# A change to a kernel

A Trainium2 kernel in Tile for eight cores. Each change is traced through the code before it is run; then its result is given, and at the end why.

## The inputs

From the reference program:

~~~python
D_MODEL = 1024
BATCH = 1
SEQ = 1024
DEPTH = 1
GRID_W = 64
CTX_LEN = 256
N_MIXERS = 2
N_MOD = 6
NORM_EPS = 1e-6
NA_HEADS = 16
NA_HEAD_DIM = D_MODEL // NA_HEADS
NA_WIN_H = 8
NA_WIN_W = 16
HY_FILTER_WIDTH = 64
HY_EMB_DIM = 33
HY_BANDS = (HY_EMB_DIM - 1) // 2
HY_SHORT_WIDTH = 3
HY_DECAY_TARGET = 1e-2
HY_SHORT_DECAY_PCT = 0.3
HY_LONG_DECAY_PCT = 1.5
D_FF = 2816
FFN_CONV_WIDTH = 3
kernel_name = 'hybrid_na_hyena_diffusion_block'
~~~

The reference program's inputs, by name, type and shape, before any split over the cores:

~~~text
x: bfloat16 [1, 1024, 1024]
c: bfloat16 [1, 1024]
ctx: bfloat16 [1, 256, 1024]
c_ctx: bfloat16 [1024]
l0_w_mod: bfloat16 [1024, 6144]
l0_b_mod: bfloat16 [6144]
l0_norm1: bfloat16 [1024]
l0_norm2: bfloat16 [1024]
l0_na_w_qkv: bfloat16 [1024, 3072]
l0_na_q_gain: bfloat16 [64]
l0_na_k_gain: bfloat16 [64]
l0_na_rpb: bfloat16 [16, 15, 31]
l0_na_w_o: bfloat16 [1024, 1024]
l0_ffn_w_up: bfloat16 [1024, 5632]
l0_ffn_conv_w: bfloat16 [3, 2816]
l0_ffn_conv_b: bfloat16 [2816]
l0_ffn_w_down: bfloat16 [2816, 1024]
l1_w_mod: bfloat16 [1024, 6144]
l1_b_mod: bfloat16 [6144]
l1_norm1: bfloat16 [1024]
l1_norm2: bfloat16 [1024]
l1_hy_w_in: bfloat16 [1024, 3072]
l1_hy_b_in: bfloat16 [3072]
l1_hy_short_w: bfloat16 [3, 3072]
l1_hy_short_b: bfloat16 [3072]
l1_hy_f_w1: bfloat16 [33, 64]
l1_hy_f_b1: bfloat16 [64]
l1_hy_f_w2: bfloat16 [64, 64]
l1_hy_f_b2: bfloat16 [64]
l1_hy_f_w3: bfloat16 [64, 64]
l1_hy_f_b3: bfloat16 [64]
l1_hy_f_wout: bfloat16 [64, 2048]
l1_hy_f_freq: bfloat16 [64]
l1_hy_d_bias: bfloat16 [1024]
l1_hy_w_out: bfloat16 [1024, 1024]
l1_hy_b_out: bfloat16 [1024]
l1_ffn_w_up: bfloat16 [1024, 5632]
l1_ffn_conv_w: bfloat16 [3, 2816]
l1_ffn_conv_b: bfloat16 [2816]
l1_ffn_w_down: bfloat16 [2816, 1024]
~~~

## The kernel

This version passes the check below. Lines that stand in the diff are not repeated here, as marked.

~~~python
# ... lines 1 to 6 stand in the diff
H16 = mybir.dt.float16
ALU = mybir.AluOpType
AF = mybir.ActivationFunctionType
AX = mybir.AxisListType
ET = mybir.EngineType
G8 = [list(range(8))]
CORES = ("core_a", "core_b", "hbm")
D = 1024
KC0 = [0, 8, 24, 40]
NKC = [23, 31, 31, 24]
KR0 = [0, 4]
NKR = [11, 12]
MSK = {0: 0, 1: 1, 2: 1, 3: 2}
NEG = 1.0e30
EPS = 1e-6
def input_shard_spec():
    return {
        "l0_na_rpb": (CORES, None, None),
        "l0_ffn_conv_w": (None, CORES),
        "l0_ffn_conv_b": (CORES,),
    }
def _masks():
    m = np.zeros((128, 6, 12 * 31), np.float32)
    for g in range(2):
        for q3, j in ((0, 0), (1, 1), (2, 3)):
            nk, nc_ = NKR[g], NKC[j]
            for p in range(128):
                qr = 8 * g + 7 - p // 16
                qc = 16 * j + 15 - p % 16
                r0 = min(max(qr - 4, 0), 8)
                c0 = min(max(qc - 8, 0), 48)
                kr = KR0[g] + np.arange(nk)
                kc = KC0[j] + np.arange(nc_)
                ok = ((kr >= r0) & (kr < r0 + 8))[:, None] & ((kc >= c0) & (kc < c0 + 16))[None, :]
                m[p, g * 3 + q3, : nk * nc_] = np.where(ok, 0.0, NEG).reshape(-1)
    return m.astype(ml_dtypes.bfloat16)
def kernel(tc, ins, outs):
    nc = tc.nc
    import contextlib
    with contextlib.ExitStack() as es:
        cp = es.enter_context(tc.tile_pool(name="const", bufs=1))
        wp = es.enter_context(tc.tile_pool(name="work", bufs=2))
# ... lines 49 to 54 stand in the diff
        def tp_tile():
            return pp.tile([128, 1024], H16, tag="tp", name="tp")
        def s_tile():
            return pp.tile([128, 1024], F32, tag="S", name="S")
        DEP = mybir.DependencyInfo(mybir.DependencyClass.Sync, mybir.DependencyReason.DATA)
        def after(inst, other):
            tc.add_manual_dep(inst.ins, other.ins.name, DEP, reason="prefetch order")
        crow = T([16, 128], BF, "crow")
        identb_d = nc.inline_tensor(np.eye(128).astype(ml_dtypes.bfloat16), name="ident_b")
        identb = T([128, 128], BF, "identb")
        nc.scalar.dma_start(out=crow[0:8, :], in_=ins["c"][0].rearrange("(a b) -> a b", b=128))
        nc.scalar.dma_start(out=crow[8:16, :], in_=ins["c_ctx"][:].rearrange("(a b) -> a b", b=128))
        nc.scalar.dma_start(out=identb[:], in_=identb_d[:])
        wm1 = T([128, 8, 256], BF, "wm1", "wm1")
        nc.sync.dma_start(
            out=wm1[:], in_=ins["l0_w_mod"].rearrange("(k p) f -> p k f", p=128)[:, :, bass.ds(pid * 256, 256)]
        )
        bm1 = T([1, 256], BF, "bm1")
        nc.sync.dma_start(out=bm1[:], in_=ins["l0_b_mod"][bass.ds(pid * 256, 256)].unsqueeze(0))
        vec = T([16, 128], BF, "vec")
        nc.sync.dma_start(out=vec[0:8, :], in_=ins["l0_norm1"][:].rearrange("(a b) -> a b", b=128))
        nc.sync.dma_start(out=vec[8:16, :], in_=ins["l0_norm2"][:].rearrange("(a b) -> a b", b=128))
        xin = T([128, 10, D], BF, "xin", "xin")
        xsrc = ins["x"][0].rearrange("(t p) d -> p t d", p=128)
        for t in range(0, 4, 2):
            nc.sync.dma_start(out=xin[:, t:t + 2, :], in_=xsrc[:, t:t + 2, :])
        wqkv = T([128, 8, 384], BF, "wqkv", "wqkv")
        wq_src = ins["l0_na_w_qkv"].rearrange("(k p) f -> p k f", p=128)
        def load_w(i):
            nc.sync.dma_start(out=wqkv[:, :, i * 128:(i + 1) * 128], in_=wq_src[:, :, bass.ds(pid * 128 + i * 1024, 128)])
        load_w(2)
        for t in range(4, 8, 2):
            nc.sync.dma_start(out=xin[:, t:t + 2, :], in_=xsrc[:, t:t + 2, :])
        idf_d = nc.inline_tensor(np.concatenate([np.eye(128), np.eye(128)[::-1]], axis=1).astype(np.float16), name="ident_h")
        idf = T([128, 256], H16, "idf")
        nc.sync.dma_start(out=idf[:], in_=idf_d[:])
        ident, flip = idf[:, 0:128], idf[:, 128:256]
        load_w(0)
        load_w(1)
        gk = T([2, 128], BF, "gk")
        for i, nm in enumerate(("l0_na_q_gain", "l0_na_k_gain")):
            nc.sync.dma_start(out=gk[i:i + 1, :].rearrange("o (h d) -> o h d", h=2),
                              in_=ins[nm][:].unsqueeze(0).unsqueeze(0).broadcast_to([1, 2, 64]))
        nc.sync.dma_start(out=xin[:, 8:10, :], in_=ins["ctx"][0].rearrange("(t p) d -> p t d", p=128))
        mk_d = nc.inline_tensor(_masks(), name="na_masks")
        mk = T([128, 6, 372], BF, "mk")
        nc.sync.dma_start(out=mk[:], in_=mk_d[:])
        cvr = T([4, 352], BF, "cvr")
        nc.sync.dma_start(out=cvr[0:3, :], in_=ins["l0_ffn_conv_w"][:, :])
        nc.sync.dma_start(out=cvr[3:4, :], in_=ins["l0_ffn_conv_b"][:].unsqueeze(0))
        identf_d = nc.inline_tensor(np.eye(64).astype(np.float32), name="ident_f")
        identf = T([64, 64], F32, "identf")
# ... lines 107 to 112 stand in the diff
        NPAD = 155
        tab = nc.dram_tensor("rpb_tab", [1, 1240], BF)
        nc.gpsimd.dma_start(out=zt[0:1, NPAD:NPAD + 930], in_=ins["l0_na_rpb"].rearrange("h a b -> (h a b)").unsqueeze(0))
        nc.gpsimd.dma_start(out=tab[:, :], in_=zt[:])
        TL = 520
        Tall = T([128, 2, TL], BF, "Tall")
        for h in range(2):
            nc.gpsimd.dma_start(
                out=Tall[:, h, :],
                in_=bass.AP(tensor=tab, offset=NPAD + h * 465 - 132, ap=[[31, 8], [1, 16], [1, TL]]),
            )
        ones = T([128, 1], BF, "ones")
        nc.vector.memset(ones[:], 1.0)
        mhalf = T([128, 1], F32, "mhalf")
        nc.vector.memset(mhalf[:], -0.5)
        epsc = T([128, 1], F32, "epsc")
        nc.vector.memset(epsc[:], EPS)
        onesr = T([1, 2], BF, "onesr")
        nc.vector.memset(onesr[:], 1.0)
        vsb = T([128, 8, 2, 65], H16, "vsb")
        nc.vector.memset(vsb[:], 1.0)
        vctx = T([128, 2, 2, 65], H16, "vctx")
        nc.vector.memset(vctx[:], 1.0)
        Bt = {}
        for g in range(2):
            for q3, j in ((0, 0), (1, 1), (2, 3)):
                for h in range(2):
                    Bt[g, q3, h] = T([128, 256 + NKR[g] * NKC[j]], BF, f"B{g}{q3}{h}")
                    nc.vector.memset(Bt[g, q3, h][:, 0:256], 0.0)
        def rsqrt(out, in_, n):
            nc.scalar.activation(out, in_, AF.Ln, bias=epsc[:, 0:1], scale=1.0 / n)
            nc.scalar.activation(out, out, AF.Exp, scale=-0.5)
        wm2 = T([128, 8, 512], BF, "wm2", "wm2")
        bm2 = T([1, 512], BF, "bm2")
        xo = T([128, D], BF, "xo")
        for i in range(2):
            nc.sync.dma_start(out=wm2[:, 4 * i:4 * i + 4, :], in_=ins["l0_w_mod"].rearrange("(k p) f -> p k f", p=128)[:, 4 * i:4 * i + 4, bass.ds(pid * 512 + 2048, 512)])
        nc.sync.dma_start(out=bm2[:], in_=ins["l0_b_mod"][bass.ds(pid * 512 + 2048, 512)].unsqueeze(0))
        for hf in range(2):
            nc.sync.dma_start(out=xo[hf * 64:(hf + 1) * 64, :], in_=ins["x"][0, bass.ds(pid * 64 + hf * 512, 64), :])
        vps = pp.tile([128, 64], BF, tag="tp", name="vps")
        nc.tensor.transpose(vps[:, 0:16], crow[:], identb[0:16, 0:16])
        craw = T([128, 16], F32, "craw")
        nc.vector.tensor_copy(craw[:], vps[:, 0:16])
        ce = T([128, 16], F32, "ce")
        nc.scalar.activation(ce[:], craw[:], AF.Exp, scale=-1.0)
        nc.vector.tensor_scalar(ce[:], ce[:], 1.0, None, ALU.add)
        nc.vector.reciprocal(ce[:], ce[:])
        sc = T([128, 8, 2], H16, "sc")
        nc.vector.tensor_tensor(sc[:].rearrange("p k c -> p c k"), craw[:].rearrange("p (c k) -> p c k", c=2),
                                ce[:].rearrange("p (c k) -> p c k", c=2), ALU.mult)
        mps = mm_tile()
        for ch in range(2):
            o = mps[:, ch * 2:ch * 2 + 2]
            for k in range(8):
                nc.tensor.matmul(o, wm1[:, k, ch * 128:(ch + 1) * 128], sc[:, k, :], start=(k == 0), stop=False)
            nc.tensor.matmul(o, bm1[0:1, ch * 128:(ch + 1) * 128], onesr[:], start=False, stop=True)
        m1 = T([128, 4], F32, "m1")
        nc.vector.tensor_copy(m1[:], mps[:, 0:4])
        m1all = T([128, 8, 4], F32, "m1all")
        with tc.collective(replica_groups=G8, shared_outs=[m1all[:]], sems=1) as cc:
            (rs,) = cc.sems
            n = cc.remote_dma_broadcast_einops(m1all[:], m1[:], remote_sem=rs, repeat="R p f -> S p R f")
            cc.wait_inc(rs, n, acquire=[m1all[:]])
# ... lines 177 to 192 stand in the diff
        nc.vector.tensor_copy(vecT[:], vps2[:, 0:16])
        N1, N2 = vecT[:, 0:8], vecT[:, 8:16]
        A1 = T([128, 8, 2], F32, "A1")
        SH1 = T([128, 8, 2], H16, "SH1")
        nc.vector.tensor_scalar(A1[:].rearrange("p k c -> p (k c)"), m1all[:, 4:8, :].rearrange("p r f -> p (r f)"), 1.0, None, ALU.add)
        nc.vector.tensor_tensor(A1[:], A1[:], N1.unsqueeze(2).broadcast_to([128, 8, 2]), ALU.mult)
        nc.vector.tensor_copy(SH1[:].rearrange("p k c -> p (k c)"), m1all[:, 0:4, :].rearrange("p r f -> p (r f)"))
        wx = T([128, 8, 384], H16, "wx")
        wc = T([128, 8, 256], H16, "wc")
        for k in range(8):
            nc.vector.tensor_scalar(wx[:, k, 256:384], wqkv[:, k, 256:384], A1[:, k, 0:1], None, ALU.mult)
        brow = [T([128, 384], F32, "brow0"), T([128, 256], F32, "brow1")]
        bcol = T([128, 6], H16, "bcol")
        def bias_cols(chunks):
            ps = mm_tile()
            for i in chunks:
                for k in range(8):
                    nc.tensor.matmul(ps[:, 2 * i:2 * i + 2], wqkv[:, k, i * 128:(i + 1) * 128], SH1[:, k, :], start=(k == 0), stop=(k == 7))
            lo, hi = 2 * chunks[0], 2 * chunks[-1] + 2
            nc.vector.tensor_copy(bcol[:, lo:hi], ps[:, lo:hi])
        def bias_row(c, chunks):
            ps = mm_tile()
            for i in chunks:
                nc.tensor.matmul(ps[:, i * 128:(i + 1) * 128], bcol[:, 2 * i + c:2 * i + c + 1].broadcast_to([128, 128]), ident, start=True, stop=True)
            lo, hi = 128 * chunks[0], 128 * chunks[-1] + 128
            d = 128 * c
# ... lines 219 to 234 stand in the diff
        vs4 = vsb[:].rearrange("p (i e) h d -> p i e (h d)", e=2)
        for j in range(4):
            for u in range(2):
                for e in range(2):
# ... lines 239 to 244 stand in the diff
            n = 128 if i < 2 else 96
            nc.tensor.transpose(gp[0:n, 2 + 4 * i:6 + 4 * i], cvr[:, i * 128:i * 128 + n], identb[0:4, 0:4])
        gT32 = T([128, 14], F32, "gT32")
        nc.vector.memset(gT32[:], 0.0)
        nc.vector.tensor_copy(gT32[:, 0:10], gp[:, 0:10])
        nc.vector.tensor_copy(gT32[0:96, 10:14], gp[0:96, 10:14])
        qkg = T([128, 1], F32, "qkg")
        nc.vector.tensor_tensor(qkg[:], gT32[:, 0:1], gT32[:, 1:2], ALU.mult)
# ... lines 253 to 264 stand in the diff
            off = 132 + (KR0[g] - 8 * g) * 31 + (KC0[j] - 16 * j)
# ... lines 266 to 309 stand in the diff
        wup = T([128, 8, 2, 352], BF, "wup")
        wu_src = ins["l0_ffn_w_up"].rearrange("(k p) f -> p k f", p=128)
        for i in range(2):
            for kk in range(0, 8, 4):
                after(nc.sync.dma_start(out=wup[:, kk:kk + 4, i, :], in_=wu_src[:, kk:kk + 4, bass.ds(pid * 352 + i * 2816, 352)]), last_qk[2])
        wdA = T([128, 3, 3, D], BF, "wdA", "big1")
        wdB = T([128, 3, 3, D], BF, "wdB")
        wdC = T([128, 3, D], BF, "wdC", "wqkv")
        wdD = T([128, 3, D], BF, "wdD")
        wdn = [wdB[:, 0], wdB[:, 1], wdB[:, 2], wdD[:], wdA[:, 0], wdA[:, 1], wdA[:, 2], wdC[:]]
        def load_wdn(s, dep):
            after(nc.sync.dma_start(out=wdn[s][:, 0:2, :], in_=ins["l0_ffn_w_down"][s * 352:s * 352 + 256, :].rearrange("(t p) f -> p t f", p=128)), dep)
            after(nc.sync.dma_start(out=wdn[s][0:96, 2, :], in_=ins["l0_ffn_w_down"][s * 352 + 256:s * 352 + 352, :]), dep)
        for s in range(3):
            load_wdn(s, last_qk[8])
        mps = mm_tile()
        for ch in range(4):
            o = mps[:, ch * 2:ch * 2 + 2]
            for k in range(8):
                nc.tensor.matmul(o, wm2[:, k, ch * 128:(ch + 1) * 128], sc[:, k, :], start=(k == 0), stop=False)
            nc.tensor.matmul(o, bm2[0:1, ch * 128:(ch + 1) * 128], onesr[:], start=False, stop=True)
        m2 = T([128, 4], F32, "m2")
        nc.vector.tensor_copy(m2[:], mps[:, 0:8].rearrange("p (a b) -> p a b", b=2)[:, :, 0])
        m2all = T([128, 32], F32, "m2all")
        with tc.collective(replica_groups=G8, shared_outs=[m2all[:]], sems=1) as cc:
            (rs,) = cc.sems
            n = cc.remote_dma_broadcast_einops(m2all[:].rearrange("p (r f) -> p r f", r=8), m2[:], remote_sem=rs, repeat="R p f -> S p R f")
            cc.wait_inc(rs, n, acquire=[m2all[:]])
        A2 = T([128, 8], F32, "A2")
        nc.vector.tensor_scalar(A2[:], m2all[:, 16:24], 1.0, None, ALU.add)
        nc.vector.tensor_tensor(A2[:], A2[:], N2, ALU.mult)
        G1, SH2, G2 = m2all[:, 0:8], m2all[:, 8:16], m2all[:, 24:32]
        xoT = T([128, 8, 128], BF, "xoT")
        tpb = pp.tile([128, 1024], BF, tag="tp", name="tpb")
        for k in range(8):
            nc.tensor.transpose(tpb[:, k * 128:(k + 1) * 128], xo[:, k * 128:(k + 1) * 128], identb[:])
        nc.vector.tensor_copy(xoT[:], tpb[:].rearrange("p (k r) -> p k r", k=8))
# ... lines 347 to 409 stand in the diff
                n = cc.remote_dma_broadcast_einops(oTr[g][:], oTs[g][:], remote_sem=rs, rearrange="R P S F -> S P R F")
                cc.wait_inc(rs, n, acquire=[oTr[g][:]])
        x1T = [T([128, 8, 64], F32, f"x1T{g}") for g in range(2)]
# ... lines 413 to 439 stand in the diff
                n = cc.remote_dma_broadcast_einops(h2all[g], h2[g][:].rearrange("p k r -> p (k r)"), remote_sem=rs, repeat="R p f -> S p R f")
                cc.wait_inc(rs, n, acquire=[h2all[g]])
        gT = [T([128, 3, 512], BF, f"gT{g}", ("mk", "gT1")[g]) for g in range(2)]
        gTr = [T([128, 8, 3, 64], BF, f"gTr{g}", f"wm{g + 1}") for g in range(2)]
        edge = T([128, 3, 4], F32, "edge")
# ... lines 445 to 480 stand in the diff
            e2 = wp.tile([128, 3], F32, tag="e2", name="e2")
            nc.scalar.activation(e2[:], e[:], AF.Gelu)
            nc.vector.tensor_tensor(gT[0][:, :, 511], e2[:], edge[:, :, 1], ALU.mult)
        def exchange_g(g):
            with tc.collective(replica_groups=G8, shared_outs=[gTr[g][:]], sems=1) as cc:
                (rs,) = cc.sems
                n = cc.remote_dma_broadcast_einops(gTr[g][:], gT[g][:].rearrange("p t (s f) -> p t s f", s=8), remote_sem=rs,
                                                   rearrange="R P t S F -> S P R t F")
# ... lines 489 to 532 stand in the diff
~~~

## The check

Each version is built for the chip and then run in the instruction-level simulator with its race detector on. The run must end, and the outputs must be finite and agree with the reference within bounds. A version can fail by a data race, a semaphore race, a deadlock, NaN or inf, wrong values, a read of memory that it has not written, or a refusal by the build. The simulator fills memory that was never written with NaN and refuses most reads of bytes that still belong to an earlier tile. Tile gives a tile its slot at its first write; tiles of one tag take their slots in the order in which the code first writes them, while other ready work may be reordered; a deadlock over slots is found when the kernel is built.

## Change 1, to the kernel above

~~~diff
--- before.py
+++ after.py
@@ -1,6 +1,6 @@
 import numpy as np
 import ml_dtypes
-from concourse import mybir
+from concourse import act_sets, mybir
 import concourse.bass as bass
 F32 = mybir.dt.float32
 BF = mybir.dt.bfloat16
@@ -49,6 +49,7 @@
         pp = es.enter_context(tc.tile_pool(name="psum", bufs=2, space=bass.MemoryType.PSUM))
         def T(shape, dt, name, tag=None):
             return cp.tile(shape, dt, name=name, tag=tag or name)
+        es.enter_context(tc.manual_schedule(engines={ET.PE, ET.Activation, ET.DVE, ET.SP, ET.Pool}))
         pid = nc.sync.partition_id()
         def mm_tile():
             return pp.tile([128, 512], F32, tag="mm", name="mm")
@@ -107,6 +108,7 @@
         nc.sync.dma_start(out=identf[:], in_=identf_d[:])
         warm = T([128, 1], F32, "warm")
         nc.vector.memset(warm[:], 1.0)
+        nc.scalar.add_instruction(mybir.InstLoadActFuncSet(name=nc.get_next_instruction_name(), act_func_set_id=[a.name for a in act_sets.SETS].index("natural_log_exp_and_others"), engine=ET.Activation, ins=[], outs=[]))
         nc.scalar.activation(warm[:], warm[:], AF.Ln)
         zt = T([1, 1240], BF, "zt")
         nc.vector.memset(zt[:], 0.0)
@@ -177,16 +179,20 @@
         xT = T([128, 8, 1280], BF, "xT", "big1")
         ss = T([128, 10], F32, "ss")
         rstd = T([128, 10], F32, "rstd")
-        for t in range(10):
+        def x_tile(t):
             tp = pp.tile([128, 1024], BF, tag="tp", name="tpx")
             for k in range(8):
                 nc.tensor.transpose(tp[:, k * 128:(k + 1) * 128], xin[:, t, k * 128:(k + 1) * 128], identb[:])
             nc.vector.tensor_copy(xT[:, :, t * 128:(t + 1) * 128], tp[:].rearrange("p (k r) -> p k r", k=8))
+        def x_stat(t):
             junk = wp.tile([128, D], BF, tag="w2", name="junk", bufs=4)
             nc.scalar.activation(junk[:], xin[:, t, :], AF.Square, accum_out=ss[:, t:t + 1])
-            if t in (3, 7, 9):
-                t0 = {3: 0, 7: 4, 9: 8}[t]
-                rsqrt(rstd[:, t0:t + 1], ss[:, t0:t + 1], D)
+        def x_rstd(t0, t1):
+            rsqrt(rstd[:, t0:t1], ss[:, t0:t1], D)
+        for t in range(4):
+            x_tile(t)
+            x_stat(t)
+        x_rstd(0, 4)
         vps2 = pp.tile([128, 64], BF, tag="tp", name="vps2")
         nc.tensor.transpose(vps2[:, 0:16], vec[0:16, :], identb[0:16, 0:16])
         vecT = T([128, 16], F32, "vecT")
@@ -219,16 +225,26 @@
             nc.vector.tensor_copy(brow[c][:, lo - d:hi - d], ps[:, lo:hi])
         bias_cols([2])
         bias_row(0, [2])
-        for t in range(8):
+        def scale_qk(w, t, c, lo):
+            if t % 2 == 0:
+                nc.vector.tensor_scalar(w[:, t, 0:256], wqkv[:, t, lo:lo + 256], A1[:, t, c:c + 1], None, ALU.mult)
+            else:
+                nc.scalar.activation(w[:, t, 0:256], wqkv[:, t, lo:lo + 256], AF.Identity, scale=A1[:, t, c:c + 1])
+        def v_tile(t):
             ps = mm_tile()
             for k in range(8):
                 nc.tensor.matmul(ps[:, 0:128], xT[:, k, t * 128:(t + 1) * 128], wx[:, k, 256:384], start=(k == 0), stop=(k == 7))
             nc.vector.scalar_tensor_tensor(vsb[:, t, :, 0:64], ps[:, 0:128].rearrange("p (h d) -> p h d", h=2), rstd[:, t:t + 1],
                                            brow[0][:, 256:384].rearrange("p (h d) -> p h d", h=2), ALU.mult, ALU.add)
-            if t % 2 == 0:
-                nc.vector.tensor_scalar(wx[:, t, 0:256], wqkv[:, t, 0:256], A1[:, t, 0:1], None, ALU.mult)
-            else:
-                nc.scalar.activation(wx[:, t, 0:256], wqkv[:, t, 0:256], AF.Identity, scale=A1[:, t, 0:1])
+        for t in range(4):
+            x_tile(t + 4)
+            x_stat(t + 4)
+            v_tile(t)
+        x_rstd(4, 8)
+        for t in range(4, 8):
+            v_tile(t)
+        for t in range(8):
+            scale_qk(wx, t, 0, 0)
         bias_cols([0, 1])
         bias_row(0, [0, 1])
         V2 = T([128, 4, 4, 130], H16, "V2")
@@ -239,6 +255,60 @@
                     d0 = (e * 2 + u) * NKC[j]
                     nc.sync.dma_start(out=V2[d0:d0 + NKC[j], :, j, :],
                                       in_=vs4[u * 64 + KC0[j]:u * 64 + KC0[j] + NKC[j], :, e, :])
+        qT = T([128, 2, 4, 8, 16], H16, "qT")
+        kT = T([128, 1280], H16, "kT")
+        ssq = T([128, 10, 4], F32, "ssq")
+        rq = T([128, 10, 4], F32, "rq")
+        last_qk = {}
+        qps = {}
+        def qk_a(t):
+            ps = mm_tile()
+            ctx = t >= 8
+            ns = 2 if ctx else 4
+            ncol = ns * 64
+            w = wc if ctx else wx
+            for k in range(8):
+                nc.tensor.matmul(ps[:, 0:256], xT[:, k, t * 128:(t + 1) * 128], w[:, k, 0:256], start=(k == 0), stop=(k == 7))
+            qp = wp.tile([128, 256], F32, tag="qp", name="qp", bufs=4)
+            qps[t] = qp
+            nc.vector.scalar_tensor_tensor(qp[:, 0:ncol], ps[:, 0:ncol], rstd[:, t:t + 1], brow[1 if ctx else 0][:, 0:ncol], ALU.mult, ALU.add)
+            if ctx:
+                nc.vector.scalar_tensor_tensor(vctx[:, t - 8, :, 0:64], ps[:, 128:256].rearrange("p (h d) -> p h d", h=2), rstd[:, t:t + 1],
+                                               brow[1][:, 128:256].rearrange("p (h d) -> p h d", h=2), ALU.mult, ALU.add)
+            sq = wp.tile([128, 256], F32, tag="sq", name="sq", bufs=2)
+            nc.scalar.activation(sq[:, 0:ncol], qp[:, 0:ncol], AF.Square)
+            return sq
+        def qk_b(t, sq):
+            ns = 2 if t >= 8 else 4
+            nc.vector.tensor_reduce(ssq[:, t, 0:ns], sq[:, 0:ns * 64].rearrange("p (s d) -> p s d", d=64), AX.X, ALU.add)
+            rsqrt(rq[:, t, 0:ns], ssq[:, t, 0:ns], 64)
+        def qk_c(t):
+            ctx = t >= 8
+            ns = 2 if ctx else 4
+            ncol = ns * 64
+            qp = qps[t]
+            qk = wp.tile([128, 256], H16, tag="qk", name="qk")
+            nc.vector.tensor_tensor(qk[:, 0:ncol].rearrange("p (s d) -> p s d", d=64), qp[:, 0:ncol].rearrange("p (s d) -> p s d", d=64),
+                                    rq[:, t, 0:ns].unsqueeze(2).broadcast_to([128, ns, 64]), ALU.mult)
+            tp = tp_tile()
+            if not ctx:
+                nc.tensor.transpose(tp[:, 0:128], qk[:, 0:128], flip)
+                nc.tensor.transpose(tp[:, 128:256], qk[:, 128:256], ident)
+                u0 = 6 - (2 * t) % 8
+                nc.scalar.activation(qT[:, t // 4, :, u0:u0 + 2, :].rearrange("p j u v -> p u j v"),
+                                     tp[:, 0:128].rearrange("p (u j v) -> p u j v", u=2, j=4), AF.Identity, scale=qkg[:, 0:1])
+                last_qk[t] = nc.scalar.copy(kT[:, t * 128:(t + 1) * 128], tp[:, 128:256])
+            else:
+                nc.tensor.transpose(tp[:, 0:128], qk[:, 0:128], ident)
+                last_qk[t] = nc.scalar.copy(kT[:, t * 128:(t + 1) * 128], tp[:, 0:128])
+        def prep_ctx():
+            for t in (8, 9):
+                x_tile(t)
+                x_stat(t)
+            x_rstd(8, 10)
+            for t in range(8):
+                scale_qk(wc, t, 1, 128)
+            bias_row(1, [1, 2])
         gp = pp.tile([128, 64], BF, tag="tp", name="gp")
         nc.tensor.transpose(gp[:, 0:2], gk[:], identb[0:2, 0:2])
         for i in range(3):
@@ -253,12 +323,6 @@
         nc.vector.tensor_scalar(qkg[:], qkg[:], -0.125, None, ALU.mult)
         CW = gT32[:, 2:14].rearrange("p (t w) -> p t w", w=4)
         CB = CW[:, :, 3]
-        for k in range(8):
-            if k % 2 == 0:
-                nc.vector.tensor_scalar(wc[:, k, :], wqkv[:, k, 128:384], A1[:, k, 1:2], None, ALU.mult)
-            else:
-                nc.scalar.activation(wc[:, k, :], wqkv[:, k, 128:384], AF.Identity, scale=A1[:, k, 1:2])
-        bias_row(1, [1, 2])
         for (g, q3, h), b in Bt.items():
             j = (0, 1, 3)[q3]
             n = NKR[g] * NKC[j]
@@ -266,44 +330,17 @@
             src = Tall[:, h, off:off + NKR[g] * 31].rearrange("p (a b) -> p a b", b=31)[:, :, 0:NKC[j]]
             nc.gpsimd.tensor_tensor(b[:, 256:256 + n].rearrange("p (a b) -> p a b", b=NKC[j]),
                                     mk[:, g * 3 + q3, 0:n].rearrange("p (a b) -> p a b", b=NKC[j]), src, ALU.subtract)
-        qT = T([128, 2, 4, 8, 16], H16, "qT")
-        kT = T([128, 1280], H16, "kT")
-        ssq = T([128, 10, 4], F32, "ssq")
-        rq = T([128, 10, 4], F32, "rq")
-        last_qk = {}
-        def qk_tile(t):
-            ps = mm_tile()
-            ctx = t >= 8
-            ns = 2 if ctx else 4
-            ncol = ns * 64
-            w = wc if ctx else wx
-            for k in range(8):
-                nc.tensor.matmul(ps[:, 0:256], xT[:, k, t * 128:(t + 1) * 128], w[:, k, 0:256], start=(k == 0), stop=(k == 7))
-            qp = wp.tile([128, 256], F32, tag="qp", name="qp")
-            nc.vector.scalar_tensor_tensor(qp[:, 0:ncol], ps[:, 0:ncol], rstd[:, t:t + 1], brow[1 if ctx else 0][:, 0:ncol], ALU.mult, ALU.add)
-            if ctx:
-                nc.vector.scalar_tensor_tensor(vctx[:, t - 8, :, 0:64], ps[:, 128:256].rearrange("p (h d) -> p h d", h=2), rstd[:, t:t + 1],
-                                               brow[1][:, 128:256].rearrange("p (h d) -> p h d", h=2), ALU.mult, ALU.add)
-            sq = wp.tile([128, 256], F32, tag="sq", name="sq")
-            nc.scalar.activation(sq[:, 0:ncol], qp[:, 0:ncol], AF.Square)
-            nc.vector.tensor_reduce(ssq[:, t, 0:ns], sq[:, 0:ncol].rearrange("p (s d) -> p s d", d=64), AX.X, ALU.add)
-            rsqrt(rq[:, t, 0:ns], ssq[:, t, 0:ns], 64)
-            qk = wp.tile([128, 256], H16, tag="qk", name="qk")
-            nc.vector.tensor_tensor(qk[:, 0:ncol].rearrange("p (s d) -> p s d", d=64), qp[:, 0:ncol].rearrange("p (s d) -> p s d", d=64),
-                                    rq[:, t, 0:ns].unsqueeze(2).broadcast_to([128, ns, 64]), ALU.mult)
-            tp = tp_tile()
-            if not ctx:
-                nc.tensor.transpose(tp[:, 0:128], qk[:, 0:128], flip[:])
-                nc.tensor.transpose(tp[:, 128:256], qk[:, 128:256], ident[:])
-                u0 = 6 - (2 * t) % 8
-                nc.scalar.activation(qT[:, t // 4, :, u0:u0 + 2, :].rearrange("p j u v -> p u j v"),
-                                     tp[:, 0:128].rearrange("p (u j v) -> p u j v", u=2, j=4), AF.Identity, scale=qkg[:, 0:1])
-                last_qk[t] = nc.scalar.copy(kT[:, t * 128:(t + 1) * 128], tp[:, 128:256])
-            else:
-                nc.tensor.transpose(tp[:, 0:128], qk[:, 0:128], ident[:])
-                last_qk[t] = nc.scalar.copy(kT[:, t * 128:(t + 1) * 128], tp[:, 0:128])
-        for t in (0, 1, 2, 8, 9, 3, 4, 5):
-            qk_tile(t)
+        order = (0, 1, 2, 3, 4, 5, 8, 9, 6, 7)
+        sqs = {}
+        for i in range(len(order) + 3):
+            if i == 2:
+                prep_ctx()
+            if i < len(order):
+                sqs[order[i]] = qk_a(order[i])
+            if 1 <= i < len(order) + 1:
+                qk_b(order[i - 1], sqs[order[i - 1]])
+            if i >= 3:
+                qk_c(order[i - 3])
         wo = T([128, 8, D], BF, "wo", "wo")
         for i in range(4):
             after(nc.sync.dma_start(out=wo[:, 2 * i:2 * i + 2, :], in_=ins["l0_na_w_o"].rearrange("(k p) f -> p k f", p=128)[:, 2 * i:2 * i + 2, :]), last_qk[0])
@@ -347,63 +384,68 @@
         kT3 = kT[:, 0:1024].rearrange("p (r c) -> p r c", c=64)
         oTs = [T([128, 8, 64], H16, f"oTs{g}") for g in range(2)]
         oTr = [T([128, 8, 64], H16, f"oTr{g}") for g in range(2)]
-        def attn(g, j):
-            q3 = MSK[j]
+        units = [(g, j, h) for g in range(2) for j in range(4) for h in range(2)]
+        st = {}
+        def geo(u):
+            g, j, h = units[u]
             nr, ncl = NKR[g], NKC[j]
             n = 256 + nr * ncl
             nb0 = min(nr, 256 // ncl)
             off = 256 - nb0 * ncl
-            S = [s_tile(), s_tile()]
-            for piece in range(3):
-                for h in range(2):
-                    hp = slice(64 * h, 64 * h + 64)
-                    lhs = qT[hp, g, 3 - j, :, :].rearrange("p u v -> p (u v)")
-                    if piece == 0:
-                        rhs, o = kT[hp, 1024:1280], S[h][:, off:off + 256]
-                    elif piece == 1:
-                        rhs = kT3[hp, KR0[g]:KR0[g] + nb0, KC0[j]:KC0[j] + ncl]
-                        o = S[h][:, off + 256:512]
-                    else:
-                        if nr == nb0:
-                            continue
-                        rhs = kT3[hp, KR0[g] + nb0:KR0[g] + nr, KC0[j]:KC0[j] + ncl]
-                        o = S[h][:, 512:512 + (nr - nb0) * ncl]
-                    nc.tensor.matmul(o, lhs, rhs, start=True, stop=True)
-            ops = mm_tile()
-            for h in range(2):
-                sb = wp.tile([128, 640], F32, tag="sb", name="sb", bufs=3)
-                mx = wp.tile([128, 1], F32, tag="mx", name="mx", bufs=4)
-                nc.vector.tensor_tensor_reduce(sb[:, 0:n], S[h][:, off:off + n], Bt[g, q3, h][:], 1.0, 3.0e38, ALU.add, ALU.min, mx[:])
-                P = wp.tile([128, 640], H16, tag="P", name="P", bufs=3)
-                nc.scalar.activation(P[:, 0:n], sb[:, 0:n], AF.Exp, bias=mx[:, 0:1], scale=-1.0)
-                tp = tp_tile()
-                chunks = [(0, 128), (128, 128)]
-                for i in range(3):
-                    w = min(4, nr - 4 * i) * ncl
-                    chunks.append((256 + 4 * i * ncl, w))
-                for ci, (c0, w) in enumerate(chunks):
-                    nc.tensor.transpose(tp[0:w, ci * 128:(ci + 1) * 128], P[:, c0:c0 + w], ident[:])
-                PT = wp.tile([128, 640], H16, tag="PT", name="PT", bufs=3)
-                nc.vector.tensor_copy(PT[:, 0:256], tp[:, 0:256])
-                w = chunks[2][1]
-                nc.vector.tensor_copy(PT[0:w, 256:512], tp[0:w, 256:512])
-                w = chunks[4][1]
-                nc.scalar.copy(PT[0:w, 512:640], tp[0:w, 512:640])
-                o = ops[:, h * 65:(h + 1) * 65]
-                for ci, (c0, w) in enumerate(chunks):
-                    if ci < 2:
-                        rhs = vctx[:, ci, h, :]
-                    else:
-                        rhs = V2[0:w, KR0[g] // 4 + ci - 2, j, h * 65:(h + 1) * 65]
-                    nc.tensor.matmul(o, PT[0:w, ci * 128:(ci + 1) * 128], rhs, start=(ci == 0), stop=(ci == 4))
-            o3 = ops[:, 0:130].rearrange("p (h d) -> p h d", h=2)
-            rc = wp.tile([128, 2, 1], F32, tag="rc", name="rc")
-            nc.vector.reciprocal(rc[:], o3[:, :, 64:65])
-            on = wp.tile([128, 2, 64], H16, tag="on", name="on")
-            nc.vector.tensor_tensor(on[:], o3[:, :, 0:64], rc[:].broadcast_to([128, 2, 64]), ALU.mult)
+            chunks = [(0, 128), (128, 128)]
+            for i in range(3):
+                chunks.append((256 + 4 * i * ncl, min(4, nr - 4 * i) * ncl))
+            return g, j, h, nr, ncl, n, nb0, off, chunks
+        def at_s(u):
+            g, j, h, nr, ncl, n, nb0, off, chunks = geo(u)
+            S = s_tile()
+            hp = slice(64 * h, 64 * h + 64)
+            lhs = qT[hp, g, 3 - j, :, :].rearrange("p u v -> p (u v)")
+            nc.tensor.matmul(S[:, off:off + 256], lhs, kT[hp, 1024:1280], start=True, stop=True)
+            nc.tensor.matmul(S[:, off + 256:512], lhs, kT3[hp, KR0[g]:KR0[g] + nb0, KC0[j]:KC0[j] + ncl], start=True, stop=True)
+            if nr > nb0:
+                nc.tensor.matmul(S[:, 512:512 + (nr - nb0) * ncl], lhs, kT3[hp, KR0[g] + nb0:KR0[g] + nr, KC0[j]:KC0[j] + ncl], start=True, stop=True)
+            sb = wp.tile([128, 640], F32, tag="sb", name="sb", bufs=2)
+            mx = wp.tile([128, 1], F32, tag="mx", name="mx", bufs=4)
+            nc.vector.tensor_tensor_reduce(sb[:, 0:n], S[:, off:off + n], Bt[g, MSK[j], h][:], 1.0, 3.0e38, ALU.add, ALU.min, mx[:])
+            P = wp.tile([128, 640], H16, tag="P", name="P", bufs=3)
+            nc.scalar.activation(P[:, 0:n], sb[:, 0:n], AF.Exp, bias=mx[:, 0:1], scale=-1.0)
+            st[u] = P
+        def at_t(u):
+            g, j, h, nr, ncl, n, nb0, off, chunks = geo(u)
+            P = st[u]
             tp = tp_tile()
-            nc.tensor.transpose(tp[:, 0:128], on[:].rearrange("p h d -> p (h d)"), flip[:])
-            return nc.vector.tensor_copy(oTs[g][:, :, 16 * j:16 * j + 16], tp[:, 0:128].rearrange("p (r c) -> p r c", c=16))
+            for ci, (c0, w) in enumerate(chunks):
+                nc.tensor.transpose(tp[0:w, ci * 128:(ci + 1) * 128], P[:, c0:c0 + w], ident)
+            PT = wp.tile([128, 640], H16, tag="PT", name="PT", bufs=3)
+            nc.vector.tensor_copy(PT[:, 0:256], tp[:, 0:256])
+            w = chunks[2][1]
+            nc.scalar.copy(PT[0:w, 256:512], tp[0:w, 256:512])
+            w = chunks[4][1]
+            nc.vector.tensor_copy(PT[0:w, 512:640], tp[0:w, 512:640])
+            st[u] = PT
+        def at_v(u):
+            g, j, h, nr, ncl, n, nb0, off, chunks = geo(u)
+            PT = st[u]
+            if h == 0:
+                st["o", g, j] = mm_tile()
+            ops = st["o", g, j]
+            o = ops[:, h * 65:(h + 1) * 65]
+            for ci, (c0, w) in enumerate(chunks):
+                rhs = vctx[:, ci, h, :] if ci < 2 else V2[0:w, KR0[g] // 4 + ci - 2, j, h * 65:(h + 1) * 65]
+                nc.tensor.matmul(o, PT[0:w, ci * 128:(ci + 1) * 128], rhs, start=(ci == 0), stop=(ci == 4))
+            if h == 1:
+                o3 = ops[:, 0:130].rearrange("p (h d) -> p h d", h=2)
+                rc = wp.tile([128, 2, 1], F32, tag="rc", name="rc")
+                nc.vector.reciprocal(rc[:], o3[:, :, 64:65])
+                on = wp.tile([128, 2, 64], H16, tag="on", name="on")
+                nc.vector.tensor_tensor(on[:], o3[:, :, 0:64], rc[:].broadcast_to([128, 2, 64]), ALU.mult)
+                st["on", g, j] = on
+        def at_n(u):
+            g, j, h = units[u]
+            tp = tp_tile()
+            nc.tensor.transpose(tp[:, 0:128], st["on", g, j][:].rearrange("p h d -> p (h d)"), flip)
+            nc.scalar.copy(oTs[g][:, :, 16 * j:16 * j + 16], tp[:, 0:128].rearrange("p (r c) -> p r c", c=16))
         def exchange_o(g):
             with tc.collective(replica_groups=G8, shared_outs=[oTr[g][:]], sems=1) as cc:
                 (rs,) = cc.sems
@@ -413,27 +455,32 @@
         h2 = [T([128, 8, 64], H16, f"h2_{g}") for g in range(2)]
         h2t = T([128, 2, 8, 512], H16, "h2t", "xin")
         h2all = [h2t[:, g] for g in range(2)]
-        def oproj(g):
-            ps = mm_tile()
-            ps3 = ps[:].rearrange("p (j r) -> p j r", j=8)
+        def oproj_a(g, half):
+            if half == 0:
+                st["ps", g] = mm_tile()
+                st["sq", g] = wp.tile([128, 8, 64], BF, tag="w2", name="sq2", bufs=4)
+                st["xA", g] = wp.tile([128, 8, 64], F32, tag="w2", name="x1A", bufs=4)
+            ps3 = st["ps", g][:].rearrange("p (j r) -> p j r", j=8)
             x1 = x1T[g]
-            sq = wp.tile([128, 8, 64], BF, tag="w2", name="sq2", bufs=4)
-            x1A = wp.tile([128, 8, 64], F32, tag="w2", name="x1A", bufs=4)
-            for j in range(8):
+            hs = slice(4 * half, 4 * half + 4)
+            for j in range(4 * half, 4 * half + 4):
                 for s in range(8):
                     nc.tensor.matmul(ps3[:, j, :], wo[:, s, j * 128:(j + 1) * 128], oTr[g][:, s, :], start=(s == 0), stop=(s == 7))
                 nc.vector.scalar_tensor_tensor(x1[:, j, :], ps3[:, j, :], G1[:, j:j + 1], xoT[:, j, g * 64:(g + 1) * 64], ALU.mult, ALU.add)
-                nc.scalar.activation(sq[:, j, :], x1[:, j, :], AF.Square)
-                nc.vector.tensor_scalar(x1A[:, j, :], x1[:, j, :], A2[:, j:j + 1], None, ALU.mult)
-            pn = mm_tile()
+            nc.scalar.activation(st["sq", g][:, hs, :], x1[:, hs, :], AF.Square)
+            nc.gpsimd.tensor_tensor(st["xA", g][:, hs, :], x1[:, hs, :], A2[:, hs].unsqueeze(2).broadcast_to([128, 4, 64]), ALU.mult)
+        def oproj_b(g):
+            pn = st["pn", g] = mm_tile()
             for j in range(8):
-                nc.tensor.matmul(pn[0:64, 0:1], sq[:, j, :], ones[:], start=(j == 0), stop=(j == 7))
-            r2 = wp.tile([64, 1], F32, tag="r2", name="r2")
+                nc.tensor.matmul(pn[0:64, 0:1], st["sq", g][:, j, :], ones[:], start=(j == 0), stop=(j == 7))
+            r2 = st["r2", g] = wp.tile([64, 1], F32, tag="r2", name="r2")
             nc.vector.tensor_scalar(r2[:], pn[0:64, 0:1], 1.0 / D, EPS, ALU.mult, ALU.add)
             nc.gpsimd.tensor_tensor(r2[:], r2[:], mhalf[0:64, 0:1], ALU.pow)
-            nc.tensor.matmul(pn[:, 64:128], r2[:, 0:1].broadcast_to([64, 128]), identf[:], start=True, stop=True)
+        def oproj_c(g):
+            pn = st["pn", g]
+            nc.tensor.matmul(pn[:, 64:128], st["r2", g][:, 0:1].broadcast_to([64, 128]), identf[:], start=True, stop=True)
             xr = wp.tile([128, 8, 64], F32, tag="w2", name="xr", bufs=4)
-            nc.vector.tensor_tensor(xr[:], x1A[:], pn[:, 64:128].unsqueeze(1).broadcast_to([128, 8, 64]), ALU.mult)
+            nc.vector.tensor_tensor(xr[:], st["xA", g][:], pn[:, 64:128].unsqueeze(1).broadcast_to([128, 8, 64]), ALU.mult)
             nc.vector.tensor_tensor(h2[g][:], xr[:], SH2.unsqueeze(2).broadcast_to([128, 8, 64]), ALU.add)
             with tc.collective(replica_groups=G8, shared_outs=[h2all[g]], sems=1) as cc:
                 (rs,) = cc.sems
@@ -445,36 +492,39 @@
         nc.gpsimd.memset(edge[:], 0.0)
         for g in range(2):
             nc.gpsimd.memset(gT[g][:, 2, :], 0.0)
-        def up(g, pre):
-            pre = iter(pre)
+        def up(g, t):
             hv = h2all[g].rearrange("p s (k r) -> p s k r", k=8)
+            n = 128 if t < 2 else 96
+            ps = s_tile()
+            pg, pa = ps[0:n, 0:512], ps[0:n, 512:1024]
+            for i, o in ((1, pg), (0, pa)):
+                for k in range(8):
+                    nc.tensor.matmul(o, wup[:, k, i, t * 128:t * 128 + n], hv[:, :, k, :], start=(k == 0), stop=(k == 7))
+            tt = wp.tile([128, 512], F32, tag="w2", name="tt", bufs=4)
+            tv = tt[0:n, :]
+            first = nc.scalar.activation(tv, pg, AF.Identity, bias=CB[0:n, t:t + 1], scale=CW[0:n, t, 1:2])
+            nc.vector.scalar_tensor_tensor(tv[:, 1:512], pg[:, 0:511], CW[0:n, t, 0:1], tv[:, 1:512], ALU.mult, ALU.add)
+            nc.vector.scalar_tensor_tensor(tv[:, 0:511], pg[:, 1:512], CW[0:n, t, 2:3], tv[:, 0:511], ALU.mult, ALU.add)
+            if g == 0:
+                nc.vector.tensor_copy(edge[0:n, t, 0:1], tv[:, 511:512])
+                nc.vector.tensor_copy(edge[0:n, t, 1:2], pa[:, 511:512])
+                nc.vector.tensor_copy(edge[0:n, t, 2:3], pg[:, 511:512])
+            else:
+                nc.vector.scalar_tensor_tensor(tv[:, 0:1], edge[0:n, t, 2:3], CW[0:n, t, 0:1], tv[:, 0:1], ALU.mult, ALU.add)
+            ge = wp.tile([128, 512], F32, tag="w2", name="ge", bufs=4)
+            nc.scalar.activation(ge[0:n, :], tv, AF.Gelu)
+            m = 511 if g == 0 else 512
+            nc.vector.tensor_tensor(gT[g][0:n, t, 0:m], pa[:, 0:m], ge[0:n, 0:m], ALU.mult)
+            return first
+        def up_edge():
+            hv = h2all[1].rearrange("p s (k r) -> p s k r", k=8)
+            pe = mm_tile()
             for t in range(3):
                 n = 128 if t < 2 else 96
-                ps = s_tile()
-                pg, pa = ps[0:n, 0:512], ps[0:n, 512:1024]
-                for i, o in ((1, pg), (0, pa)):
-                    for k in range(8):
-                        nc.tensor.matmul(o, wup[:, k, i, t * 128:t * 128 + n], hv[:, :, k, :], start=(k == 0), stop=(k == 7))
-                tt = wp.tile([128, 512], F32, tag="w2", name="tt", bufs=4)
-                tv = tt[0:n, :]
-                first = nc.scalar.activation(tv, pg, AF.Identity, bias=CB[0:n, t:t + 1], scale=CW[0:n, t, 1:2])
-                nc.vector.scalar_tensor_tensor(tv[:, 1:512], pg[:, 0:511], CW[0:n, t, 0:1], tv[:, 1:512], ALU.mult, ALU.add)
-                nc.vector.scalar_tensor_tensor(tv[:, 0:511], pg[:, 1:512], CW[0:n, t, 2:3], tv[:, 0:511], ALU.mult, ALU.add)
-                if g == 0:
-                    nc.vector.tensor_copy(edge[0:n, t, 0:1], tv[:, 511:512])
-                    nc.vector.tensor_copy(edge[0:n, t, 1:2], pa[:, 511:512])
-                    nc.vector.tensor_copy(edge[0:n, t, 2:3], pg[:, 511:512])
-                else:
-                    nc.vector.tensor_copy(edge[0:n, t, 3:4], pg[:, 0:1])
-                    nc.vector.scalar_tensor_tensor(tv[:, 0:1], edge[0:n, t, 2:3], CW[0:n, t, 0:1], tv[:, 0:1], ALU.mult, ALU.add)
-                ge = wp.tile([128, 512], F32, tag="w2", name="ge", bufs=4)
-                nc.scalar.activation(ge[0:n, :], tv, AF.Gelu)
-                s = next(pre, None)
-                if s is not None:
-                    load_wdn(s, first)
-                m = 511 if g == 0 else 512
-                nc.vector.tensor_tensor(gT[g][0:n, t, 0:m], pa[:, 0:m], ge[0:n, 0:m], ALU.mult)
-        def fix_edge():
+                for k in range(8):
+                    nc.tensor.matmul(pe[0:n, t:t + 1], wup[:, k, 1, t * 128:t * 128 + n], hv[:, 0, k, 0:1], start=(k == 0), stop=(k == 7))
+            nc.vector.tensor_copy(edge[:, 0:2, 3], pe[:, 0:2])
+            nc.vector.tensor_copy(edge[0:96, 2, 3:4], pe[0:96, 2:3])
             e = wp.tile([128, 3], F32, tag="e", name="e")
             nc.vector.tensor_tensor(e[:], edge[:, :, 3], CW[:, :, 2], ALU.mult)
             nc.vector.tensor_tensor(e[:], e[:], edge[:, :, 0], ALU.add)
@@ -489,44 +539,73 @@
                 cc.wait_inc(rs, n, acquire=[gTr[g][:]])
         fin = [T([64, D], BF, f"fin{g}", ("xo", "Tall")[g]) for g in range(2)]
         finr = [T([64, 8, D], BF, f"finr{g}", ("wo", "xin")[g]) for g in range(2)]
-        def down(g):
+        def down(g, parts):
             ps = mm_tile()
             ps3 = ps[:].rearrange("p (j r) -> p j r", j=8)
-            for j in range(8):
-                for s in range(8):
-                    for t in range(3):
-                        n = 128 if t < 2 else 96
-                        nc.tensor.matmul(ps3[:, j, :], wdn[s][0:n, t, j * 128:(j + 1) * 128], gTr[g][0:n, s, t, :],
-                                         start=(s == 0 and t == 0), stop=(s == 7 and t == 2))
-            od = wp.tile([128, 8, 64], F32, tag="w2", name="od", bufs=4)
-            nc.vector.tensor_tensor(od[:], ps3, G2.unsqueeze(2).broadcast_to([128, 8, 64]), ALU.mult)
-            ob = wp.tile([128, 8, 64], BF, tag="w2", name="ob", bufs=4)
-            nc.vector.tensor_tensor(ob[:], od[:], x1T[g][:], ALU.add)
-            tp = pp.tile([64, 1024], BF, tag="tp", name="tpo")
-            for j in range(8):
-                nc.tensor.transpose(tp[:, j * 128:(j + 1) * 128], ob[:, j, :], identb[:])
-            nc.vector.tensor_copy(fin[g][:, 0:512], tp[:, 0:512])
-            nc.scalar.copy(fin[g][:, 512:1024], tp[:, 512:1024])
-            with tc.collective(replica_groups=G8, shared_outs=[finr[g][:]], sems=1) as cc:
-                (rs,) = cc.sems
-                n = cc.remote_dma_broadcast_einops(finr[g][:], fin[g][:], remote_sem=rs, repeat="R p f -> S p R f")
-                cc.wait_inc(rs, n, acquire=[finr[g][:]])
-            nc.sync.dma_start(out=outs[0][0, g * 512:(g + 1) * 512, :].rearrange("(s p) d -> p s d", p=64), in_=finr[g][:])
-        for j in range(4):
-            attn(0, j)
-            if j == 1:
-                qk_tile(6)
-                qk_tile(7)
-        exchange_o(0)
-        for j in range(4):
-            attn(1, j)
-        oproj(0)
+            nj = 8 // parts
+            for pt in range(parts):
+                j0 = pt * nj
+                js = slice(j0, j0 + nj)
+                for j in range(j0, j0 + nj):
+                    for s in range(8):
+                        for t in range(3):
+                            n = 128 if t < 2 else 96
+                            nc.tensor.matmul(ps3[:, j, :], wdn[s][0:n, t, j * 128:(j + 1) * 128], gTr[g][0:n, s, t, :],
+                                             start=(s == 0 and t == 0), stop=(s == 7 and t == 2))
+                od = wp.tile([128, nj, 64], F32, tag="w2", name="od", bufs=4)
+                nc.vector.tensor_tensor(od[:], ps3[:, js, :], G2[:, js].unsqueeze(2).broadcast_to([128, nj, 64]), ALU.mult)
+                ob = wp.tile([128, nj, 64], BF, tag="w2", name="ob", bufs=4)
+                nc.vector.tensor_tensor(ob[:], od[:], x1T[g][:, js, :], ALU.add)
+                w = nj * 128
+                tp = pp.tile([64, 1024], BF, tag="tp", name="tpo")
+                for j in range(nj):
+                    nc.tensor.transpose(tp[:, j * 128:(j + 1) * 128], ob[:, j, :], identb[:])
+                c0 = j0 * 128
+                fs = fin[g][:, c0:c0 + w]
+                nc.vector.tensor_copy(fs[:, 0:w // 2], tp[:, 0:w // 2])
+                nc.scalar.copy(fs[:, w // 2:w], tp[:, w // 2:w])
+                fr = finr[g][:, :, c0:c0 + w] if parts == 1 else finr[g][:].rearrange("p s (a d) -> p (s a) d", a=parts)[:, pt * 8:pt * 8 + 8, :]
+                with tc.collective(replica_groups=G8, shared_outs=[fr], sems=1) as cc:
+                    (rs,) = cc.sems
+                    n = cc.remote_dma_broadcast_einops(fr, fs, remote_sem=rs, repeat="R p f -> S p R f")
+                    cc.wait_inc(rs, n, acquire=[fr])
+                nc.sync.dma_start(out=outs[0][0, g * 512:(g + 1) * 512, c0:c0 + w].rearrange("(s p) d -> p s d", p=64), in_=fr)
+        N = len(units)
+        for i in range(N + 4):
+            if i < N:
+                at_s(i)
+            if 0 <= i - 2 < N:
+                at_t(i - 2)
+            if 0 <= i - 3 < N:
+                at_v(i - 3)
+            u = i - 4
+            if 0 <= u < N and units[u][2] == 1:
+                at_n(u)
+            if i == 11:
+                exchange_o(0)
+            if i == 14:
+                oproj_a(0, 0)
+            if i == 15:
+                oproj_a(0, 1)
+            if i == 16:
+                oproj_b(0)
+            if i == 17:
+                oproj_c(0)
         exchange_o(1)
-        up(0, range(3, 6))
-        oproj(1)
-        up(1, range(6, 8))
-        fix_edge()
+        up(0, 0)
+        oproj_a(1, 0)
+        oproj_a(1, 1)
+        up(0, 1)
+        oproj_b(1)
+        oproj_c(1)
+        up(0, 2)
+        up_edge()
         exchange_g(0)
+        first = up(1, 0)
+        for s in range(3, 8):
+            load_wdn(s, first)
+        up(1, 1)
+        up(1, 2)
         exchange_g(1)
-        down(0)
-        down(1)
+        down(0, 1)
+        down(1, 2)
~~~

### Trace

1. Hunks in order.
 - Import of `act_sets`.
 - `tc.manual_schedule` over PE, Activation, DVE, SP and Pool.
 - An `InstLoadActFuncSet` before the warm `AF.Ln`.
 - The x loop split into `x_tile`, `x_stat`, `x_rstd`; tiles 0-3 first, 4-7 beside V, 8-9 in `prep_ctx` (tags `tp`, `w2`; tiles `xT`, `ss`, `rstd`).
 - `scale_qk` for `wx` and `wc`.
 - `qk_tile` cut into `qk_a`, `qk_b`, `qk_c` (`qp` bufs 2 to 4, `sq` 2).
 - `attn` cut into `at_s`, `at_t`, `at_v`, `at_n` (`sb` bufs 3 to 2).
 - `oproj` cut in three, with one product moved to Pool.
 - `up` per chunk; `up_edge` recomputes one gate column in PSUM.
 - `down` takes `parts`; `finr[1]` is viewed as two blocks.
 - A new main loop of 20 trips.

2. Space. `qp` is 256 fp32, 1024 B, and gains two buffers: +2048 B. `sb` is 640 fp32, 2560 B, and loses one: -2560 B. The net is -512 B. No constant tile is added. PSUM keeps `tp` 2 banks, `S` 2 x 2, `mm` 2, in all 8. It fits.

3. x and V. `v_tile(0)` needs `rstd[:, 0:1]`, `xT` tile 0, `wx[:, k, 256:384]` and `brow[0][:, 256:384]`. `x_rstd(0, 4)`, `x_tile(0)`, the `wx` loop and `bias_row(0, [2])` all stand earlier. `v_tile(4)` follows `x_rstd(4, 8)`, and trips 0-3 have made tiles 4-7. `bias_row(1, [1, 2])` reads `bcol` columns 3 and 5, made by `bias_cols([0, 1])` and `bias_cols([2])`, with d=128 giving columns 0:256. Every byte has an earlier writer.

4. The qk pipeline. Order is 0,1,2,3,4,5,8,9,6,7, over 13 trips. At i=0 only `qk_a(0)` runs. At i=2 `prep_ctx` runs, then `qk_a(2)` and `qk_b(1)`. At i=3 `qk_a(3)` writes the fourth `qp`, and `qk_c(0)` reads the first. Does the fifth `qp`, at i=4, find a slot in program order? The last reader of the first is `qk_c(0)`, on trip 3, so it does. `sq` of trip i needs the buffer read by `qk_b` in trip i-1. Tile 8 arrives at i=6, after `prep_ctx` made `xT`, `rstd[:, 8:10]`, `wc` and `brow[1]`. `qkg`, used by `qk_c`, is written from `gT32` above the loop. At i=12 `qk_c(7)` fills the last of `qT` and `kT`, ahead of all attention. `last_qk[0]`, `[2]` and `[8]` exist before the `after(...)` calls that use them.

5. Attention, numbers. For j=0, `ncl`=23, `nb0`=11, off=3: columns 3:259, then 259:512, which is 253 = 11 x 23. For j=1, `nb0`=8, off=8, 248 columns. For j=3, `nb0`=10, off=16, 240 columns. The rest starts at 512, the next bank, and `if nr > nb0` skips the empty case g=0, j=0. The greatest n is 256+12*31 = 628, within 640. No matmul crosses a bank, and every column read from `off` to `off+n` is written.

6. Attention, slots. Trip i runs `at_s(i)`, `at_t(i-2)`, `at_v(i-3)`, `at_n(i-4)`. `P` has 3 buffers: `P` 3 at i=3 takes that of `P` 0, last read in `at_t(0)` on trip 2. `S`, `sb` and `mx` are consumed inside `at_s`. `PT` of unit u is made at trip u+2 and read at u+3. `on` is made by the h=1 unit in `at_v` and read one trip later. `st[u]` changes from `P` to `PT` in `at_t(u)`, before `at_v(u)`.

7. Could `mm` deadlock, now that each engine follows written order and `ops` spans two trips? Sequence: `ops` of pair 5 ends at i=14; `ps` of `oproj_a(0, 0)` starts there; `ops` 6 starts at i=15 on the other slot, with `ps` finished by `oproj_a(0, 1)` on the same trip; `ops` 6 ends at i=16, then `pn` takes the slot of `ps`; at i=17 `ops` 7 takes that of `ops` 6. Each new user follows the old one's last reader in the text, so no cycle forms.

8. `exchange_o(0)` at i=11 follows `at_n(7)`, the fourth column group of g=0. `exchange_o(1)` follows trip 19, where `at_n(15)` ran. All cores run the same text, so cross-core waits meet in one order.

9. `w2`, 4 buffers: sq2, xA, xr of g=0; tt, ge; sq2, xA of g=1; tt, ge; xr; tt, ge. The tightest point is `up(0, 1)`, with sq2 and xA of g=1 alive. tt and ge of `up(0, 0)` are finished, which leaves two slots. xr follows `oproj_b(1)`, which ends sq2. No wait points forward.

10. Shared tags. `h2t` takes `xin` at i=17, after `x_tile(9)` and `x_stat(9)`. `wdA` takes `big1` and `wdC` takes `wqkv` in `load_wdn`, after all of `qk_a` and `scale_qk`. `finr[0]` takes `wo` after `oproj_a(1, 1)`. `finr[1]` takes `xin` after `up_edge` and `up(1, 2)`. Each follows the last old reader.

11. Pool's new product reads `x1T` and `A2` and writes `w2`, all SBUF; the Trainium skill bars GpSimd from PSUM, and none is touched. `PT` copies by ACT and DVE share a PSUM bank of `tp`. Can they collide? Tile serializes any same-bank pair of two engines within a tensor, and that orders them.

12. `up_edge`. `hv[:, 0, k, 0:1]` is token 512, the first of half 1, and i=1 is the gate: the value that `pg[:, 0:1]` of `up(1, t)` held. `oproj_c(1)` fills `h2all[1]` first. Three groups share a bank of `pe`; each starts after the previous one has stopped, and the Trainium skill's PSUM page says the flag clears bits, not data. Column 2 is read on 96 rows only; `edge` rows 96-127 keep Pool's memset zero. `gT[0][:, :, 511]` is written before `exchange_g(0)`.

13. `down(1, 2)`: nj=4, w=512. "p s (a d) -> p (s a) d" gives [64, 16, 512], and blocks 0-7 and 8-15 are disjoint and hold all 8192 elements. `fr` is only a receive area; the output DMA uses the same `fr`, with `c0` 0 or 512. `fs` is written 0:256 by DVE and 256:512 by ACT. The second part's matmuls share the `ps` bank with the first part's read, which the same tracking orders.

14. The table load. The Trainium skill says `natural_log_exp_and_others` holds exp and ln, that cheap functions sit in every set, and that a function missing from the set gives garbage without a fault. Gelu needs another set; the kernel before had no explicit load, so loads are inserted for it. Whether that insertion accepts an explicit one is not in the printed lines.

15. Weighing. No printed line leaves a byte unwritten, a slot cycle or a missing wait. The riskiest new access is `ops` beside `ps` and `pn` in two `mm` slots, closed by both halves of `oproj_a` preceding `oproj_b`. The table load and the strict order remain as residual risk. The forecast is a pass.

Verdict before the run: it passes the check (chance of passing: 77 in 100).

### Result

The version passed the check.

## Why change 1 passed

A near version deadlocked:

~~~text
concourse.bass_interp.DeadlockException: Deadlock detected!
Tile qp_618 (needed by I-619, InstTensorScalarPtr from kernel.py::274) is waiting for a slot of tag 'qp' (without tag= or offset=, a tile's tag is its name) of pool 'work' (bufs=3); all of that tag's slots are held by qp_535, qp_548, qp_602.
If the tiles on a line above must be live at the same time, raise bufs= for their tag or give some of them another tag.
Core 0, ins I-621, InstActivation from kernel.py::279 deadlocked waiting for instruction I-619, InstTensorScalarPtr from kernel.py::274 to complete in instruction I-621
[cut]
~~~

From that version to this one:

~~~diff
--- before.py
+++ after.py
@@ -270,5 +270,5 @@
             for k in range(8):
                 nc.tensor.matmul(ps[:, 0:256], xT[:, k, t * 128:(t + 1) * 128], w[:, k, 0:256], start=(k == 0), stop=(k == 7))
-            qp = wp.tile([128, 256], F32, tag="qp", name="qp", bufs=3)
+            qp = wp.tile([128, 256], F32, tag="qp", name="qp", bufs=4)
             qps[t] = qp
             nc.vector.scalar_tensor_tensor(qp[:, 0:ncol], ps[:, 0:ncol], rstd[:, t:t + 1], brow[1 if ctx else 0][:, 0:ncol], ALU.mult, ALU.add)
~~~

The likeliest break was the staggered qk loop. On trip i=3 the text runs `qk_a(3)`, then `qk_b(2)`, then `qk_c(0)`. `qk_a(3)` writes a fourth `qp`, while tiles 0, 1 and 2 still wait for their last reader, the `tensor_tensor` in `qk_c`. So four are live at once, and `bufs=4` in `qp = wp.tile([128, 256], F32, tag="qp", name="qp", bufs=4)` covers exactly that. On trip 4 the fifth reuses the slot that `qk_c(0)` freed on trip 3, and this repeats up to the last `qk_a` on trip 9.

The near version differs only in `bufs=3`. Its message has `qp_618`, needed by I-619, waiting while qp_535, qp_548 and qp_602 hold all slots. These are likely tiles 3, 0, 1 and 2; the jump from 548 to 602 fits `prep_ctx()` before `qk_a(2)`. I-621, likely the `Square` into `sq`, waits on I-619. The reader that would free tile 0's slot is written later on the same Vector queue, and `manual_schedule` likely keeps written order.

The rule, from message and code: where an engine keeps written order and the last readers of a tag's live tiles are written on it after the next tile's first write, the tag needs as many buffers as those tiles still live when the next is first written, plus one for the next itself.

The near version yields no program, so nothing reaches a chip.

The trace in hindsight. The forecast was right. Step 4 decided it: it put the fourth `qp` on trip 3 ahead of `qk_c(0)` and found the fifth's slot freed on that trip; the near version's deadlock confirms that count.

Recounted: -512 B in step 2, 628 columns in step 5, `mm` users over trips 14 to 17 in step 7, 8192 elements in step 13.

Step 14 rested on unprinted behaviour: whether an explicit table load is accepted. The pass settles that for the build and the simulator; on a chip it is not run. Step 7's premise that engines follow written order was a reading of `manual_schedule`; the near version's message fits it.

To carry over. When a loop is software-pipelined under a fixed written order, count for each tag the tiles whose last reader is written after the next tile's first write, and check that `bufs` is at least that count plus one.
